# A change to a kernel

A Trainium2 kernel in raw Bass for eight cores. Each change is traced through the code before it is run; then its result is given, and at the end why.

## The inputs

From the reference program:

~~~python
D_MODEL = 1024
BATCH = 8
SEQ = 2048
DEPTH = 1
DEC_BATCH = 16
DEC_SEQ = 2048
MIX_WIDTH = D_MODEL
RET_WIDTH = MIX_WIDTH // 2
SSM_WIDTH = MIX_WIDTH - RET_WIDTH
RET_HEADS = 4
RET_HEAD_DIM = RET_WIDTH // RET_HEADS
RET_CHUNK = 128
ROPE_BASE = 10000.0
SSM_GROUP = 16
SSM_GROUPS = SSM_WIDTH // SSM_GROUP
SSM_STATE = 64
DT_MIN = 1e-3
DT_MAX = 1e-1
D_FF = 2816
CONV_WIDTH = 3
EPS = 1e-6
IN_WIDTH = 4 * RET_WIDTH + SSM_WIDTH
def setup_inputs(seed: int = 0) -> dict:
    key = jax.random.key(seed)
    ks = jax.random.split(key, 24)
    f32 = jnp.float32
    nrm = lambda k, s, sc: jax.random.normal(k, s, f32) * sc
    n_idx = jnp.arange(SSM_STATE, dtype=f32)
    sdir = (DEPTH, 2, SSM_GROUPS)
    return {
        "x_prompt": jax.random.normal(ks[0], (BATCH, SEQ, D_MODEL), f32),
        "x_sample": jax.random.normal(ks[1], (DEC_BATCH, DEC_SEQ, D_MODEL), f32),
        "norm_mix": 1.0 + nrm(ks[2], (DEPTH, D_MODEL), 0.02),
        "w_in": nrm(ks[3], (DEPTH, D_MODEL, IN_WIDTH), D_MODEL ** -0.5),
        "ret_gn_gain": 1.0 + nrm(ks[4], (DEPTH, RET_WIDTH), 0.02),
        "s5_lambda_re": -0.5 + nrm(ks[5], sdir + (SSM_STATE,), 0.01),
        "s5_lambda_im": math.pi * n_idx + nrm(ks[6], sdir + (SSM_STATE,), 0.01),
        "s5_log_dt": jax.random.uniform(ks[7], sdir, f32, math.log(DT_MIN), math.log(DT_MAX)),
        "s5_B_re": nrm(ks[8], sdir + (SSM_STATE, SSM_GROUP), (2 * SSM_GROUP) ** -0.5),
        "s5_B_im": nrm(ks[9], sdir + (SSM_STATE, SSM_GROUP), (2 * SSM_GROUP) ** -0.5),
        "s5_C_re": nrm(ks[10], sdir + (SSM_GROUP, SSM_STATE), SSM_STATE ** -0.5),
        "s5_C_im": nrm(ks[11], sdir + (SSM_GROUP, SSM_STATE), SSM_STATE ** -0.5),
        "s5_D": nrm(ks[12], (DEPTH, SSM_WIDTH), 1.0),
        "s5_glu_w": nrm(ks[13], (DEPTH, SSM_WIDTH, SSM_WIDTH), SSM_WIDTH ** -0.5),
        "s5_glu_b": nrm(ks[14], (DEPTH, SSM_WIDTH), 0.01),
        "w_out": nrm(ks[15], (DEPTH, MIX_WIDTH, D_MODEL), MIX_WIDTH ** -0.5),
        "norm_ffn": 1.0 + nrm(ks[16], (DEPTH, D_MODEL), 0.02),
        "w_up": nrm(ks[17], (DEPTH, D_MODEL, 2 * D_FF), D_MODEL ** -0.5),
        "conv_w": nrm(ks[18], (DEPTH, CONV_WIDTH, 2 * D_FF), CONV_WIDTH ** -0.5),
        "conv_b": nrm(ks[19], (DEPTH, 2 * D_FF), 0.01),
        "w_down": nrm(ks[20], (DEPTH, D_FF, D_MODEL), D_FF ** -0.5),
        "norm_final": 1.0 + nrm(ks[21], (D_MODEL,), 0.02),
    }
~~~

## The kernel

This version passes the check below. Parts that the changes do not touch are left out, as marked.

~~~python
import math
import contextlib
import numpy as np
import concourse.bass as bass
import concourse.mybir as mybir
from concourse.alu_op_type import AluOpType as ALU
from concourse.bass_utils import run_bass_kernel_spmd
F32 = mybir.dt.float32
BF16 = mybir.dt.bfloat16
AF = mybir.ActivationFunctionType
EPS = 1e-6
L = 2048
DM = 1024
NSEQ = 3
NCORES = 8
DFF = 2816
NCT = 22
LN_G = [math.log(1.0 - 2.0 ** (-5.0 - h)) for h in range(4)]
G256 = [math.exp(256.0 * lg) for lg in LN_G]
LNSC = math.log(128.0 ** -0.5)
TWO_PI = 2.0 * math.pi
MAGIC = 12582912.0
SIN_SCALE = 6.283185
WIN_COLS = 3584
WIN = 410
WINDOWS = [(a, min(a + WIN, L)) for a in range(0, L, WIN)]
GROUPS = [(0, 1), (2, 3), (4,)]
TILES = [range(0, 6), range(6, 12), range(12, 16)]
RING = 1024
NPAIR = NCT // 2
NWU = 3
SCAN = [("in", j) for j in range(1, 8)] + [("across", j) for j in range(1, 16)] + [("carry", j) for j in range(7)]
SCAN_AT = {(0, 0): range(0, 2), (0, 3): range(2, 3), (0, 6): range(3, 4), (0, 9): range(4, 5), (0, 13): range(5, 6), (0, 17): range(6, 7)}
# ... lines 34 to 36 left out
FS_AT = {(3, 12): 0, (3, 14): 1, (3, 16): 2, (3, 18): 3, (4, 2): 4, (4, 3): 5, (4, 4): 6, (4, 5): 7}
class Sig:
    def __init__(self, nc, st, name, counts, step=1):
        self.sem = st.enter_context(nc.semaphore(name))
        self.name = name
        self.step = step
        self.n = 0
        self.old = counts.get(name)
        self.now = {}
        counts[name] = self.now
    def __call__(self, *key):
        self.n += self.step
        self.now[key] = self.n
        return self.sem, self.step
    def __getitem__(self, key):
        if not isinstance(key, tuple):
            key = (key,)
        if self.old is None:
            return self.sem, 1
        return self.sem, self.old[key]
class Mem:
    def __init__(self, big, cap):
        self.big = big
        self.cap = cap
        self.top = 0
        self.hw = 0
    def alloc(self, nbytes, dt=BF16, pattern=None, **kw):
        nbytes = (nbytes + 63) // 64 * 64
        off = self.top
        self.top += nbytes
        self.hw = max(self.hw, self.top)
        assert self.top <= self.cap, ("SBUF overflow", self.top, self.cap)
        ap = self.big[:, off // 2:(off + nbytes) // 2]
        if dt is F32:
            ap = ap.bitcast(F32)
        if pattern is not None:
            ap = ap.rearrange(pattern, **kw)
        return ap
def emit(nc, counts):
    def din(name, shape, dt=F32):
        return nc.dram_tensor(name, list(shape), dt, kind="ExternalInput").ap()
    x_d = din("x", [NSEQ, L, DM])
    y_d = nc.dram_tensor("y", [NSEQ, L, DM], F32, kind="ExternalOutput").ap()
# ... lines 80 to 99 left out
    wI = nc.dram_tensor("wI_s", [128, 8 * WIN_COLS], BF16).ap()
    wG = nc.dram_tensor("wG_s", [512, 512], BF16).ap()
    wO = nc.dram_tensor("wO_s", [DM, DM], BF16).ap()
    wU = nc.dram_tensor("wU_s", [128, NPAIR * 4096], BF16).ap()
    wD = nc.dram_tensor("wD_s", [DFF, DM], BF16).ap()
    x1_d = nc.dram_tensor("x1_s", [NSEQ, L, DM], F32).ap()
    s5taps = nc.dram_tensor("s5taps_s", [16, 32 * 496], BF16).ap()
    s5sum = nc.dram_tensor("s5sum_s", [128, 16384], BF16).ap()
    s5far = nc.dram_tensor("s5far_s", [128, 16384], BF16).ap()
    CAP = 207 * 1024
    with contextlib.ExitStack() as st:
        big = st.enter_context(nc.sbuf_tensor("big", [128, CAP // 2], BF16))
        ph = [st.enter_context(nc.psum_tensor("ph%d" % i, [128, 1024], F32)) for i in range(4)]
        M = Mem(big, CAP)
        def sig(name, step=1):
            return Sig(nc, st, name, counts, step)
        def pbf(i):
            return ph[i // 2][:, i % 2 * 512:(i % 2 + 1) * 512]
        def pbb(i):
            return pbf(i).bitcast(BF16)
        H0, H1 = slice(0, 64), slice(64, 128)
        ident = M.alloc(256)
# ... lines 122 to 124 left out
        COS = M.alloc(4096)
        SINS = M.alloc(4096)
        Dm = M.alloc(4 * 384 * 4, F32, "p (h n) -> p h n", h=4)
        XI = M.alloc(4096, F32, "p (h n) -> p h n", h=4)
        ZFB = M.alloc(64, F32)
# ... lines 130 to 135 left out
        MPB = M.alloc(9 * 256, F32, "p (q r g) -> p q r g", q=9, r=2)
        stat = M.alloc(6 * 16 * 4, F32, "p (a i) -> p a i", a=6)
        MBASE = M.top
        def at(kb, nbytes, dt=BF16, pattern=None, **kw):
            M.top = MBASE + int(kb * 1024)
            return M.alloc(nbytes, dt, pattern, **kw)
        CE, CLSC, CMH = 0, 1, 2
# ... lines 143 to 165 left out
        EB = [M.alloc(2048, F32, "p (g t) -> p g t", g=32) for _ in range(2)]
        EC = [M.alloc(2048, F32, "p (g t) -> p g t", g=32) for _ in range(2)]
# ... lines 168 to 182 left out
        FB = [M.alloc(8192, BF16, "p (r m) -> p r m", r=2) for _ in range(2)]
        FC = [M.alloc(16384, F32, "p (r m) -> p r m", r=2) for _ in range(2)]
# ... lines 185 to 188 left out
        V = at(32, 16384, BF16, "p (i c) -> p i c", i=16)
# ... lines 190 to 192 left out
        UJ = at(48, 16384, BF16, "p (k g m) -> p k g m", k=2, g=32)
# ... lines 194 to 196 left out
        NX = 4
# ... lines 198 to 220 left out
        on = [M.alloc(2048, F32) for _ in range(2)]
        Fs = at(80, 16384, BF16, "p (m j) -> p m j", m=64)
        WFr = [at(96 + 16 * i, 16384, BF16, "p (g m) -> p g m", g=32) for i in range(2)]
        WX = at(48, 32 * 384 * 2, BF16, "p (g m) -> p g m", g=32)
        YJ = at(128.5, 16384, BF16, "p (t c) -> p t c", t=16)
# ... lines 226 to 230 left out
        hbs2 = [at(132 + 2 * i, 2048) for i in range(2)]
# ... lines 232 to 235 left out
        wdn = at(44, NCT * 2048, BF16, "p (c n) -> p c n", c=NCT)
        h2T = at(88, 32768, BF16, "p (k t) -> p k t", k=8)
        wup = [at(kb, 8192, BF16, "p (k v n) -> p k v n", k=8, v=2) for kb in (152.5, 132.5, 140.5)]
# ... lines 239 to 250 left out
        cv_o, cv_up, cv_dn, cv_g = sig("cv_o", 16), sig("cv_up", 16), sig("cv_dn", 16), sig("cv_g", 16)
# ... lines 252 to 260 left out
        p_grp, a_gs, v_r, g_rot, g_qf, g_qb = sig("p_grp"), sig("a_gs"), sig("v_r"), sig("g_rot"), sig("g_qf"), sig("g_qb")
        p_trk, a_K, p_kv, v_R, a_Rbf = sig("p_trk"), sig("a_K"), sig("p_kv"), sig("v_R"), sig("a_Rbf")
        p_sc, v_Sm, p_o, a_sq, p_mean = sig("p_sc"), sig("v_Sm"), sig("p_o"), sig("a_sq"), sig("p_mean")
        a_oln, a_ors, v_on, g_mixr, v_scan = sig("a_oln"), sig("a_ors"), sig("v_on"), sig("g_mixr"), sig("v_scan")
        g_fz, a_Fs, l_wx, l_wf = sig("g_fz"), sig("a_Fs"), sig("l_wx", 16), [sig("l_wf%d" % i, 16) for i in range(2)]
        p_y, a_YJ, v_YJ, p_try, a_yg = sig("p_y"), sig("a_YJ"), sig("v_YJ"), sig("p_try"), sig("a_yg")
        l_gluw, p_glu, a_gt, g_mixs, v_mixs = sig("l_gluw", 16), sig("p_glu"), sig("a_gt"), sig("g_mixs"), sig("v_mixs")
        l_wo, l_nf, l_xr = sig("l_wo", 16), sig("l_nf", 16), [sig("l_xr%d" % i, 16) for i in range(2)]
        p_op, v_x1, a_ss2, g_rs2, v_hb2 = sig("p_op"), sig("v_x1"), sig("a_ss2"), sig("g_rs2"), sig("v_hb2")
        p_tr2, a_h2T, st_x1 = sig("p_tr2"), sig("a_h2T"), [sig("st_x1%d" % i, 16) for i in range(3)]
        l_wup, l_wdn, l_nfb = [sig("l_wup%d" % i, 16) for i in range(NWU)], sig("l_wdn", 16), sig("l_nfb", 16)
        p_z, a_z, v_c1, v_c2 = sig("p_z"), sig("a_z"), sig("v_c1"), sig("v_c2")
        a_gl, g_aT, p_dn, v_x2, l_x1 = sig("a_gl"), sig("g_aT"), sig("p_dn"), sig("v_x2"), [sig("l_x1%d" % i, 16) for i in range(3)]
        a_ss3, g_rs3, v_yo, st_y = sig("a_ss3"), sig("g_rs3"), sig("v_yo"), [sig("st_y%d" % i, 16) for i in range(2)]
        UNIT_V, UNIT_U = 20480, 24576
        def unit_q(which, h):
            return (which * 4 + h) * 2048
        def unit_g(h):
            return 16384 + h * 1024
        def wI_unit(off, ncols):
            return wI[:, off:off + 8 * ncols].rearrange("p (k c) -> p k c", k=8)
        def w_in_cols(c0, ncols):
            return w_in_d.rearrange("(k p) c -> p k c", p=128)[:, :, c0:c0 + ncols]
        def done_by(a, v, n):
            return a if n % 2 == 0 else v
# ... lines 286 to 349 left out
        def sp_heads(sync, s):
            for h in range(1, 4):
                load_head(sync, s, h, "g")
                load_head(sync, s, h, "k")
                load_head(sync, s, h, "q")
# ... lines 355 to 368 left out
            sync.wait_ge(*p_try[s, 3, 1])
            sync.dma_start(out=nffnb, in_=nffn_d.partition_broadcast(128)).then_inc(*l_nf(s))
        def sp_outproj(sync, s):
            for i in range(17):
                if i < 16:
                    if i >= 2:
                        sync.wait_ge(*v_x1[s, i - 2, 1])
                    sync.dma_start(out=xt2[i % 2], in_=x_d[s, i * 128:(i + 1) * 128, :]).then_inc(*l_xr[i % 2](s, i))
                if i == 2:
                    if s == 0:
                        sync.wait_ge(*cv_dn[0])
                    sync.wait_ge(*v_mixs[s, 14])
                    sync.wait_ge(*g_mixs[s, 15])
                    sync.dma_start(out=wdn, in_=wD.rearrange("(c p) n -> p c n", p=128)).then_inc(*l_wdn(s))
                if i >= 1:
                    sync.wait_ge(*v_x1[s, i - 1, 1])
                    sync.dma_start(out=x1_d[s, (i - 1) * 128:i * 128, :], in_=x1[(i - 1) % 3]).then_inc(*st_x1[(i - 1) % 3](s, i - 1))
        def sp_ffn(sync, s):
            sync.wait_ge(*v_hb2[s, 15])
            sync.wait_ge(*p_tr2[s, 15])
            if s == 0:
                sync.wait_ge(*cv_up[NPAIR - 1, 1])
            def load_wup(gi, cp):
                n = gi * NPAIR + cp
                if n >= NWU:
                    pg, pc = divmod(n - NWU, NPAIR)
                    sync.wait_ge(*p_z[s, GROUPS[pg][-1], pc * 2 + 1, 1])
                sync.dma_start(out=wup[n % NWU].rearrange("p k v n -> p (k v n)"), in_=wU[:, cp * 4096:(cp + 1) * 4096]).then_inc(*l_wup[n % NWU](s, n))
            def load_x1(i):
                if i >= 3:
                    sync.wait_ge(*v_yo[s, i - 3])
                else:
                    sync.wait_ge(*st_x1[15 % 3][s, 15])
                    sync.wait_ge(*st_x1[14 % 3][s, 14])
                    sync.wait_ge(*st_x1[13 % 3][s, 13])
                sync.dma_start(out=x1[i % 3], in_=x1_d[s, i * 128:(i + 1) * 128, :]).then_inc(*l_x1[i % 3](s, i))
            def store_y(gi):
                for i in TILES[gi]:
                    sync.wait_ge(*v_yo[s, i])
                    sync.dma_start(out=y_d[s, i * 128:(i + 1) * 128, :], in_=yo[i % 2]).then_inc(*st_y[i % 2](s, i))
                    if i + 3 < 16:
                        load_x1(i + 3)
            for gi in range(len(GROUPS)):
                for cp in range(NWU):
                    load_wup(gi, cp)
                if gi == 0:
                    for i in range(3):
                        load_x1(i)
                    sync.dma_start(out=nfbc, in_=nfin_d.partition_broadcast(128)).then_inc(*l_nfb(s))
                else:
                    store_y(gi - 1)
                for cp in range(NWU, NPAIR):
                    load_wup(gi, cp)
            store_y(len(GROUPS) - 1)
        def pool_program(gpsimd):
            for k, v in cvals.items():
                gpsimd.memset(cst[:, k:k + 1], float(v)).then_inc(*c_cst(k))
            gpsimd.memset(identf, 0.0).then_inc(*c_pool("id0"))
            gpsimd.wait_ge(*c_pool["id0"])
            gpsimd.affine_select(out=identf, in_=identf, pattern=[[-1, 128]], compare_op=ALU.not_equal, fill=1.0, base=0,
                                 channel_multiplier=1).then_inc(*c_pool("identf"))
            gpsimd.memset(onesm, 1.0 / 128.0).then_inc(*c_pool("onesm"))
            gpsimd.iota(out=pidx[:, 0:1], pattern=[[0, 1]], base=0, channel_multiplier=1, allow_small_or_imprecise_dtypes=True).then_inc(*c_pool("pidx"))
            gpsimd.iota(out=lidx, pattern=[[1, 2048]], base=0, channel_multiplier=0, allow_small_or_imprecise_dtypes=True).then_inc(*c_pool("lidx"))
            gpsimd.iota(out=nd, pattern=[[1, 384]], base=-128, channel_multiplier=-1, allow_small_or_imprecise_dtypes=True).then_inc(*c_pool("nd"))
            gpsimd.iota(out=nidx, pattern=[[1, 256]], base=0, channel_multiplier=0, allow_small_or_imprecise_dtypes=True).then_inc(*c_pool("nidx"))
            gpsimd.dma_start(out=wI_unit(UNIT_V, 512), in_=w_in_cols(2560, 512)).then_inc(*cv_v(0))
            gpsimd.dma_start(out=wI_unit(UNIT_U, 512), in_=w_in_cols(3072, 512)).then_inc(*cv_u(0))
            for h in range(4):
                gpsimd.dma_start(out=wI_unit(unit_g(h), 128), in_=w_in_cols(2048 + h * 128, 128)).then_inc(*cv_h[h](0))
                gpsimd.dma_start(out=wI_unit(unit_q(1, h), 256), in_=w_in_cols(1024 + h * 256, 256)).then_inc(*cv_h[h](1))
                gpsimd.dma_start(out=wI_unit(unit_q(0, h), 256), in_=w_in_cols(h * 256, 256)).then_inc(*cv_h[h](2))
            gpsimd.wait_ge(*c_dve["pw"])
            for ri, PW in enumerate((PWr, PWi)):
                gpsimd.tensor_copy(out=EB[ri][H0, :, :], in_=PW[H0, 15::-1, :].rearrange("p q g -> p g q")).then_inc(*c_et("B", ri, 0))
                gpsimd.tensor_copy(out=EB[ri][H1, :, :], in_=PW[H1, 0:16, :].rearrange("p q g -> p g q")).then_inc(*c_et("B", ri, 1))
            for ri, PW in enumerate((PWr, PWi)):
                gpsimd.tensor_copy(out=EC[ri][H0, :, :], in_=PW[H0, 1:17, :].rearrange("p q g -> p g q")).then_inc(*c_et("C", ri, 0))
                gpsimd.tensor_copy(out=EC[ri][H1, :, :], in_=PW[H1, 16:0:-1, :].rearrange("p q g -> p g q")).then_inc(*c_et("C", ri, 1))
            for q in range(4):
                gpsimd.wait_ge(*a_sT[q, 3])
                gpsimd.dma_start(out=s5sum[:, q * 4096:(q + 1) * 4096], in_=stgB[q % 2]).then_inc(*st_sum[q % 2](q))
            gpsimd.dma_start(out=wO, in_=w_out_d).then_inc(*cv_o(0))
            gpsimd.dma_start(out=wG, in_=glu_w_d).then_inc(*cv_g(0))
            far_v = s5far.rearrange("p (r q m) -> p r q m", r=2, q=4)
            for q in range(4):
                gpsimd.wait_ge(*a_far[q, 1])
                gpsimd.dma_start(out=far_v[:, :, q, :], in_=stgC[q % 2]).then_inc(*st_far[q % 2](q))
            gpsimd.wait_ge(*a_tap[31])
            gpsimd.dma_start(out=s5taps, in_=taps[0:16, :, :].rearrange("p g m -> p (g m)")).then_inc(*st_tap(0))
            for s in range(NSEQ):
                for i in range(16):
                    rstd(gpsimd, a_ss[s, i], g_rs(s, i), 0, i)
                pool_heads(gpsimd, s)
                pool_glu(gpsimd, s)
                for i in range(16):
                    rstd(gpsimd, a_ss2[s, i], g_rs2(s, i), 2, i)
                pool_ffn(gpsimd, s)
        def rstd(gpsimd, squares, done, a, i):
            gpsimd.wait_ge(*squares)
            gpsimd.tensor_single_scalar(out=stat[:, a, i:i + 1], in_=stat[:, a, i:i + 1], scalar=EPS, op=ALU.add).then_inc(*g_eps(a, g_eps.n))
            gpsimd.wait_ge(g_eps.sem, g_eps.n)
            gpsimd.tensor_tensor(out=stat[:, a + 1, i:i + 1], in0=stat[:, a, i:i + 1], in1=cst[:, CMH:CMH + 1], op=ALU.pow).then_inc(*done)
        def convert_wup(gpsimd, cp, vg):
            dst = wU[:, cp * 4096:(cp + 1) * 4096].rearrange("p (k v n) -> p k v n", k=8, v=2)[:, :, vg, :]
            src = w_up_d.rearrange("(k p) n -> p k n", p=128)[:, :, vg * DFF + cp * 256:vg * DFF + (cp + 1) * 256]
            gpsimd.dma_start(out=dst, in_=src).then_inc(*cv_up(cp, vg))
        def pool_heads(gpsimd, s):
            for hh in range(5):
# ... lines 478 to 508 left out
        def pool_glu(gpsimd, s):
# ... lines 510 to 516 left out
            if s == 0:
                for c in range(2):
                    gpsimd.dma_start(out=wD[c * 1408:(c + 1) * 1408, :], in_=w_down_d[c * 1408:(c + 1) * 1408, :]).then_inc(*cv_dn(c - 1))
            for n in range(1, 16, 2):
                tb, ct = divmod(n, 4)
# ... lines 522 to 524 left out
        def pool_ffn(gpsimd, s):
            for gi, grp in enumerate(GROUPS):
                if gi > 0:
                    for i in TILES[gi - 1]:
                        rstd(gpsimd, a_ss3[s, i], g_rs3(s, i), 4, i)
                    gpsimd.wait_ge(*p_dn[s, TILES[gi - 1][-1]])
                for k, (c, w) in enumerate((c, w) for c in range(NCT) for w in grp):
                    a, b = WINDOWS[w]
# ... lines 533 to 535 left out
                    if cut < b:
                        inst = gpsimd.tensor_tensor(out=aT[:, c, 0:b - cut], in0=glb[k % 2][:, cut - a:b - a], in1=acc[k % 2][0][:, cut - a:b - a], op=ALU.mult)
                    inst.then_inc(*g_aT(s, w, c))
            for i in TILES[-1]:
                rstd(gpsimd, a_ss3[s, i], g_rs3(s, i), 4, i)
        def act_program(scalar):
            act_setup(scalar)
            for s in range(NSEQ):
                act_norm(scalar, s)
                act_u(scalar, s)
                act_heads(scalar, s)
                act_s5out(scalar, s)
                act_outproj(scalar, s)
                act_ffn(scalar, s)
        def act_setup(scalar):
# ... lines 551 to 565 left out
            for k in ("sin", "cos"):
                scalar.wait_ge(*c_dve[k + "_arg"])
                scalar.activation(out=ta if k == "sin" else tb_, in_=ta if k == "sin" else tb_, func=AF.Sin, scale=SIN_SCALE).then_inc(*c_act(k))
            for q in range(4):
                for b in range(4):
                    scalar.wait_ge(*p_sT[q, b])
                    if q >= 2 and b == 0:
                        scalar.wait_ge(*st_sum[q % 2][q - 2])
                    scalar.activation(out=stgB[q % 2][:, b * 1024:(b + 1) * 1024], in_=pbb(b), func=AF.Copy).then_inc(*a_sT(q, b))
            for q in range(4):
                for r in range(2):
                    scalar.wait_ge(*c_dve["C", q, r])
                    if q >= 2 and r == 0:
                        scalar.wait_ge(*st_far[q % 2][q - 2])
                    scalar.activation(out=stgC[q % 2][:, r, :], in_=FC[q % 2][:, r, :], func=AF.Copy).then_inc(*a_far(q, r))
                for gl in range(8):
                    g = q * 8 + gl
                    scalar.wait_ge(*p_tap[g])
                    scalar.activation(out=taps[0:16, g, :], in_=pbf(4 + g % 4)[0:16, 0:496], func=AF.Copy).then_inc(*a_tap(g))
        def act_norm(scalar, s):
            for i in range(18):
# ... lines 587 to 591 left out
                if i >= 2 and i % 2 == 0:
                    t = i - 2
                    scalar.wait_ge(*p_tr[s, t])
                    scalar.activation(out=hT[:, :, t * 128:(t + 1) * 128], in_=pbb(t % 2).rearrange("p (k t) -> p k t", k=8), func=AF.Copy).then_inc(*a_hT(s, t))
                if i >= 3 and i % 2 == 1:
                    t = i - 3
                    scalar.wait_ge(*p_v[s, t])
                    scalar.activation(out=V[:, t, :], in_=pbf(2 + t % 2), func=AF.Copy).then_inc(*a_V(s, t))
        def act_u(scalar, s):
            for t in range(0, 16, 2):
                scalar.wait_ge(*p_u[s, t])
                scalar.activation(out=UJ[:, t // 8, :, (t % 8) * 16:(t % 8 + 1) * 16], in_=pbf(4 + t % 4).rearrange("p (g c) -> p g c", g=32), func=AF.Copy).then_inc(*a_UJ(s, t))
                if t >= 10:
                    act_ub(scalar, s, t - 10)
# ... lines 606 to 609 left out
            for b in range(16):
                scalar.wait_ge(*p_sum[s, b])
                scalar.activation(out=Sxj[H0, :, b * 2:b * 2 + 2, :].rearrange("p r g j -> p g r j"), in_=pbf(4 + b % 4)[H0, :].rearrange("p (g r j) -> p g r j", g=2, r=2), func=AF.Copy).then_inc(*a_Sx(s, b))
        def act_ub(scalar, s, m):
            kh, g8 = divmod(m, 4)
            scalar.wait_ge(*p_tru[s, m, 0])
            scalar.activation(out=Ub[:, kh, g8 * 8:g8 * 8 + 4, :].rearrange("p g j -> p (g j)"), in_=pbf(m % 2 * 2), func=AF.Copy).then_inc(*a_Ub(s, m))
        def act_heads(scalar, s):
            for hh in range(5):
                for n in range(20):
                    if hh < 4 and n < 4:
                        scalar.wait_ge(*p_grp[s, hh, n])
                        scalar.activation(out=mixT[:, hh, n * 512:(n + 1) * 512], in_=pbf((hh * 20 + n) % 4), func=AF.Silu).then_inc(*a_gs(s, hh, n))
                    if hh > 0:
                        act_ret(scalar, s, hh - 1, n)
                    if (hh, n) in FS_AT:
                        act_fs(scalar, s, FS_AT[hh, n])
        def act_ret(scalar, s, h, n):
# ... lines 628 to 634 left out
            if 2 <= n < 9:
                r = n - 2
                scalar.wait_ge(*v_R[s, h, r])
                scalar.activation(out=Rbf[:, r, :, :].rearrange("p a e -> p (a e)"), in_=R32, func=AF.Copy).then_inc(*a_Rbf(s, h, r))
            if n in (11, 13, 15, 17):
                b4 = (n - 11) // 2
# ... lines 641 to 652 left out
        def act_fs(scalar, s, m):
            if m == 0:
                scalar.wait_ge(*v_scan[s, len(SCAN) - 1, 3])
            if m == 4:
                scalar.wait_ge(*p_grp[s, 3, 19])
            rows = slice(m // 2 * 16, m // 2 * 16 + 16)
            if m % 2 == 0:
                scalar.activation(out=Fs[H0, rows, 16:128], in_=Sxm[H0, rows, 0:112], func=AF.Copy).then_inc(*a_Fs(s, m, 0))
                scalar.activation(out=Fs[H0, rows, 1:16], in_=Sxm[H0, rows, 112:127], func=AF.Copy).then_inc(*a_Fs(s, m))
            else:
                scalar.activation(out=Fs[H1, rows, 0:112], in_=Sxm[H1, rows, 111::-1], func=AF.Copy).then_inc(*a_Fs(s, m, 0))
                scalar.activation(out=Fs[H1, rows, 112:127], in_=Sxm[H1, rows, 126:111:-1], func=AF.Copy).then_inc(*a_Fs(s, m))
        def act_s5out(scalar, s):
            for ct in range(5):
                for m in range(4):
                    if ct < 4 and m % 2 == 0:
                        n = ct * 4 + m
                        scalar.wait_ge(*p_y[s, n])
                        scalar.activation(out=YJ[:, :, n * 32:(n + 1) * 32].rearrange("p t (g c) -> p g t c", g=2),
                                          in_=pbf(n % 4).rearrange("p (g t c) -> p g t c", g=2, t=16), func=AF.Copy).then_inc(*a_YJ(s, n))
                    if ct > 0 and m >= 2:
                        th = m - 2
                        scalar.wait_ge(*p_try[s, ct - 1, th])
                        scalar.activation(out=yg[:, ct - 1, :].rearrange("p (j t) -> p j t", t=16)[:, :, th * 8:(th + 1) * 8],
                                          in_=ph[2 + th][:].rearrange("p (t j) -> p j t", t=8), func=AF.Gelu_apprx_tanh).then_inc(*a_yg(s, ct - 1, th))
            for n in range(16):
                ct = n % 4
                scalar.wait_ge(*p_glu[s, n])
                if n >= 4:
                    scalar.wait_ge(*(g_mixs if n % 2 else v_mixs)[s, n - 4])
                scalar.activation(out=gt[n % 4], in_=pbf(n % 4), func=AF.Sigmoid, bias=glub[:, ct:ct + 1]).then_inc(*a_gt(s, n))
        def act_outproj(scalar, s):
            for i in range(18):
                if i < 16:
                    scalar.wait_ge(*v_x1[s, i, 1])
                    if i > 0:
                        scalar.wait_ge(*a_ss2[s, i - 1])
                    scalar.activation(out=junk2, in_=x1[i % 3], func=AF.Square, scale=1.0 / 32.0, accum_out=stat[:, 2, i:i + 1]).then_inc(*a_ss2(s, i))
                if i >= 2:
                    t = i - 2
                    scalar.wait_ge(*p_tr2[s, t])
                    scalar.activation(out=h2T[:, :, t * 128:(t + 1) * 128], in_=pbb(4 + t % 2).rearrange("p (k t) -> p k t", k=8), func=AF.Copy).then_inc(*a_h2T(s, t))
        def act_ffn(scalar, s):
            if s == 0:
                scalar.wait_ge(*l_small["cw"][0])
                scalar.wait_ge(*l_small["cb"][0])
            def gelu(gi, k):
                grp = GROUPS[gi]
                c, w = k // len(grp), grp[k % len(grp)]
                a, b = WINDOWS[w]
                scalar.wait_ge(*v_c2[s, w, c, 1])
                if gi > 0 or k >= 2:
                    pg, pk = (gi, k - 2) if k >= 2 else (gi - 1, NCT * len(GROUPS[gi - 1]) - 2 + k)
                    scalar.wait_ge(*g_aT[s, GROUPS[pg][pk % len(GROUPS[pg])], pk // len(GROUPS[pg])])
                scalar.activation(out=glb[k % 2][:, 0:b - a], in_=acc[k % 2][1][:, 0:b - a], func=AF.Gelu_apprx_tanh).then_inc(*a_gl(s, w, c))
            def squares(gi):
                for i in TILES[gi]:
                    scalar.wait_ge(*v_x2[s, i])
                    if i > 0:
                        scalar.wait_ge(*a_ss3[s, i - 1])
                    scalar.activation(out=junk3, in_=x1[i % 3], func=AF.Square, scale=1.0 / 32.0, accum_out=stat[:, 4, i:i + 1]).then_inc(*a_ss3(s, i))
            for gi, grp in enumerate(GROUPS):
                for k, (c, w) in enumerate((c, w) for c in range(NCT) for w in grp):
                    a, b = WINDOWS[w]
                    off = 1 if a > 0 else 0
                    for vg in range(2):
                        ch = vg * NCT + c
                        scalar.wait_ge(*p_z[s, w, c, vg])
                        if vg == 0 and (gi > 0 or k >= 2):
                            pg, pk = (gi, k - 2) if k >= 2 else (gi - 1, NCT * len(GROUPS[gi - 1]) - 2 + k)
                            scalar.wait_ge(*g_aT[s, GROUPS[pg][pk % len(GROUPS[pg])], pk // len(GROUPS[pg])])
                        scalar.activation(out=acc[k % 2][vg][:, 0:b - a], in_=pbf((k % 2) * 2 + vg)[:, off:off + b - a], func=AF.Identity,
                                          scale=cw[:, ch, 1:2], bias=cb[:, ch:ch + 1]).then_inc(*a_z(s, w, c, vg))
                    if k > 0:
                        gelu(gi, k - 1)
                    if k == 1 and gi > 0:
                        squares(gi - 1)
                gelu(gi, NCT * len(grp) - 1)
            squares(len(GROUPS) - 1)
        def dve_program(vector):
            dve_rope_tables(vector)
            dve_s5_tables(vector)
            dve_s5_weights(vector)
            for s in range(NSEQ):
                dve_norm(vector, s)
                dve_u(vector, s)
                dve_heads(vector, s)
                dve_s5out(vector, s)
                dve_outproj(vector, s)
                dve_ffn(vector, s)
        def chained(vector, inst, *key):
            key = key or (c_dve.n,)
            inst.then_inc(*c_dve(*key))
            vector.wait_ge(c_dve.sem, c_dve.n)
# ... lines 747 to 749 left out
            chained(vector, ops.tensor_copy(out=ident, in_=identf), "ident")
# ... lines 751 to 764 left out
        def dve_rope_last(vector):
            ops = vector
            vector.wait_ge(*c_act["sin"])
            chained(vector, ops.tensor_scalar(out=SINS, in0=ta, scalar1=sgn[:, 0:1], scalar2=None, op0=ALU.mult))
            vector.wait_ge(*c_act["cos"])
            chained(vector, ops.tensor_copy(out=COS, in_=tb_), "rope")
        def dve_s5_tables(vector):
            ops = vector
            def tt(out, in0, in1, op, *key):
                chained(vector, ops.tensor_tensor(out=out, in0=in0, in1=in1, op=op), *key)
            def ts(out, in_, scalar, op):
                chained(vector, ops.tensor_single_scalar(out=out, in_=in_, scalar=scalar, op=op))
            def stt(out, in0, scalar, in1, op0, op1):
                chained(vector, ops.scalar_tensor_tensor(out=out, in0=in0, scalar=scalar, in1=in1, op0=op0, op1=op1))
            lr, li, dt, t0, t1, t2 = (sm[n] for n in ("lr", "li", "dt", "t0", "t1", "t2"))
            AR, AI = sm["AR"], sm["AI"]
# ... lines 781 to 811 left out
            def cmul(orr, oii, ar, ai, br, bi):
                k = ar.shape[1]
                bb, ib = br.unsqueeze(1).to_broadcast([128, k, 32]), bi.unsqueeze(1).to_broadcast([128, k, 32])
                tt(cA[:, 0:k, :], ar, bb, ALU.mult)
                tt(cB[:, 0:k, :], ai, ib, ALU.mult)
                tt(orr, cA[:, 0:k, :], cB[:, 0:k, :], ALU.subtract)
                tt(cA[:, 0:k, :], ar, ib, ALU.mult)
                tt(cB[:, 0:k, :], ai, bb, ALU.mult)
                tt(oii, cA[:, 0:k, :], cB[:, 0:k, :], ALU.add)
# ... lines 821 to 825 left out
            AR, AI = PWr[:, 1, :], PWi[:, 1, :]
# ... lines 827 to 847 left out
            def tt(out, in0, in1, op, *key):
                chained(vector, ops.tensor_tensor(out=out, in0=in0, in1=in1, op=op), *key)
            def bc_g(ap):
                return ap[:, 0:32].unsqueeze(2).to_broadcast([128, 32, 16])
            def v4(ap):
                return ap.rearrange("p (g t c) -> p g t c", g=8, t=16)
            def bX(ap, q):
                return ap[:, q * 8:(q + 1) * 8, :].unsqueeze(2).to_broadcast([128, 8, 16, 16])
            def bE(ap, q):
                return ap[:, q * 8:(q + 1) * 8, :].unsqueeze(3).to_broadcast([128, 8, 16, 16])
# ... lines 858 to 925 left out
        def dve_ub(vector, s, m):
            kh, g8 = divmod(m, 4)
            vector.wait_ge(*p_tru[s, m, 1])
            vector.tensor_copy(out=Ub[:, kh, g8 * 8 + 4:g8 * 8 + 8, :].rearrange("p g j -> p (g j)"), in_=pbf(m % 2 * 2 + 1)).then_inc(*v_Ub(s, m))
# ... lines 930 to 942 left out
        def dve_rot(vector, s, h, n):
            tb, part = divmod((n - 4) % 8, 2)
            ui = (n - 4) // 2
            dst, table = (r1, COS) if part == 0 else (r2, SINS)
            vector.wait_ge(*p_grp[s, h, n])
            if part == 0 and ui >= 2:
                vector.wait_ge(*g_rot[s, h, 1 - (ui - 2) // 4, (ui - 2) % 4])
            if part == 0 and ui < 2 and h > 0:
                vector.wait_ge(*g_rot[s, h - 1, 0, 2 + ui])
            vector.tensor_tensor(out=dst[ui % 2], in0=pbf((h * 20 + n) % 4), in1=table[:, tb * 512:(tb + 1) * 512], op=ALU.mult).then_inc(*v_r(s, h, n))
# ... lines 953 to 1002 left out
        def dve_s5out(vector, s):
            for n in range(1, 16, 2):
                vector.wait_ge(*p_y[s, n])
                vector.tensor_copy(out=YJ[:, :, n * 32:(n + 1) * 32].rearrange("p t (g c) -> p g t c", g=2),
                                   in_=pbf(n % 4).rearrange("p (g t c) -> p g t c", g=2, t=16)).then_inc(*v_YJ(s, n))
            for n in range(0, 16, 2):
                tb, ct = divmod(n, 4)
                tsl = slice(tb * 512, (tb + 1) * 512)
                vector.wait_ge(*a_gt[s, n])
                vector.tensor_tensor(out=mixT[:, 4 + ct, tsl], in0=gt[n % 4], in1=yg[:, ct, tsl], op=ALU.mult).then_inc(*v_mixs(s, n))
        def dve_outproj(vector, s):
            for i in range(17):
                if i < 16:
                    b = i % 2
                    if i >= 3:
                        vector.wait_ge(*st_x1[i % 3][s, i - 3])
                    for hf in range(2):
                        hsl = slice(hf * 512, (hf + 1) * 512)
                        vector.wait_ge(*p_op[s, i, hf])
                        vector.wait_ge(*l_xr[b][s, i])
                        vector.tensor_tensor(out=x1[i % 3][:, hsl], in0=pbf(b * 2 + hf), in1=xt2[b][:, hsl], op=ALU.add).then_inc(*v_x1(s, i, hf))
                if i > 0:
                    t = i - 1
                    if t == 0:
                        vector.wait_ge(*l_nf[s])
                    vector.wait_ge(*g_rs2[s, t])
                    if t >= 2:
                        vector.wait_ge(*p_tr2[s, t - 2])
                    vector.scalar_tensor_tensor(out=hbs2[t % 2], in0=x1[t % 3], scalar=stat[:, 3, t:t + 1], in1=nffnb, op0=ALU.mult, op1=ALU.mult).then_inc(*v_hb2(s, t))
        def dve_ffn(vector, s):
            if s == 0:
                vector.wait_ge(*l_small["cw"][0])
            def finish(gi):
                if gi == 0:
                    vector.wait_ge(*l_nfb[s])
                for i in TILES[gi]:
                    vector.wait_ge(*p_dn[s, i])
                    vector.wait_ge(*l_x1[i % 3][s, i])
                    for hf in range(2):
                        hsl = slice(hf * 512, (hf + 1) * 512)
                        inst = vector.tensor_tensor(out=x1[i % 3][:, hsl], in0=pbf(4 + (i % 2) * 2 + hf), in1=x1[i % 3][:, hsl], op=ALU.add)
                    inst.then_inc(*v_x2(s, i))
                    vector.wait_ge(*g_rs3[s, i])
                    if i >= 2:
                        vector.wait_ge(*st_y[i % 2][s, i - 2])
                    vector.scalar_tensor_tensor(out=yo[i % 2], in0=x1[i % 3], scalar=stat[:, 5, i:i + 1], in1=nfbc, op0=ALU.mult, op1=ALU.mult).then_inc(*v_yo(s, i))
            for gi, grp in enumerate(GROUPS):
                for k, (c, w) in enumerate((c, w) for c in range(NCT) for w in grp):
                    a, b = WINDOWS[w]
                    n = b - a
                    lo = 1 if a == 0 else 0
                    hi_ = n - 1 if b == L else n
                    off = 1 if a > 0 else 0
                    for vg in range(2):
                        A_ = acc[k % 2][vg]
                        vector.wait_ge(*a_z[s, w, c, vg])
                        vector.scalar_tensor_tensor(out=A_[:, lo:n], in0=pbf((k % 2) * 2 + vg)[:, off + lo - 1:off + n - 1], scalar=cw[:, vg * NCT + c, 0:1],
                                                    in1=A_[:, lo:n], op0=ALU.mult, op1=ALU.add).then_inc(*v_c1(s, w, c, vg))
                    for vg in range(2):
                        A_ = acc[k % 2][vg]
                        vector.wait_ge(*v_c1[s, w, c, vg])
                        vector.scalar_tensor_tensor(out=A_[:, 0:hi_], in0=pbf((k % 2) * 2 + vg)[:, off + 1:off + 1 + hi_], scalar=cw[:, vg * NCT + c, 2:3],
                                                    in1=A_[:, 0:hi_], op0=ALU.mult, op1=ALU.add).then_inc(*v_c2(s, w, c, vg))
                    if k == 1 and gi > 0:
                        finish(gi - 1)
            finish(len(GROUPS) - 1)
        def pe_program(tensor):
            pe_setup(tensor)
            for s in range(NSEQ):
                pe_norm(tensor, s)
                pe_u(tensor, s)
                pe_heads(tensor, s)
                pe_s5out(tensor, s)
                pe_outproj(tensor, s)
                pe_ffn(tensor, s)
        def pe_setup(tensor):
# ... lines 1079 to 1089 left out
            for g in range(32):
# ... lines 1091 to 1101 left out
                tensor.matmul(out[:, 240:256], lhsT=BBi[:, g, :], rhs=Cn_[:, g, :], start=False, stop=False)
                tensor.matmul(out[:, 240:256], lhsT=identf[0:16, 0:16], rhs=diagD[0:16, g, :], start=False, stop=True).then_inc(*p_tap(g))
        def pe_norm(tensor, s):
            if s > 0:
# ... lines 1106 to 1172 left out
        def pe_heads(tensor, s):
            tensor.wait_ge(*a_V[s, 14])
            tensor.wait_ge(*v_V[s, 15])
            for hh in range(5):
                for n in range(20):
                    if hh < 4:
                        pe_group(tensor, s, hh, n)
                    if hh > 0:
                        pe_ret(tensor, s, hh - 1, n)
# ... lines 1182 to 1199 left out
        def pe_ret(tensor, s, h, n):
# ... lines 1201 to 1252 left out
            if n in (13, 15, 17, 19):
# ... lines 1254 to 1257 left out
                else:
                    tensor.wait_ge(*v_R[s, h, 6])
                tensor.matmul(pbf(4), lhsT=onesm, rhs=sq[b4 % 2], start=True, stop=True).then_inc(*p_mean(s, h, b4))
        def pe_s5out(tensor, s):
            tensor.wait_ge(*v_r[s, 3, 19])
# ... lines 1263 to 1305 left out
        def pe_outproj(tensor, s):
# ... lines 1307 to 1309 left out
            for i in range(18):
                if i < 16:
                    b = i % 2
                    if i % 4 == 0:
                        tensor.wait_ge(*v_mixs[s, i + 2])
                        tensor.wait_ge(*g_mixs[s, i + 3])
                    for hf in range(2):
                        if i >= 2:
                            tensor.wait_ge(*v_x1[s, i - 2, hf])
                        for kt in range(8):
                            inst = tensor.matmul(pbf(b * 2 + hf), lhsT=mixT[:, kt, i * 128:(i + 1) * 128], rhs=wo[:, kt, hf * 512:(hf + 1) * 512], start=kt == 0, stop=kt == 7)
                        inst.then_inc(*p_op(s, i, hf))
                if i >= 2:
                    t = i - 2
                    tensor.wait_ge(*v_hb2[s, t])
                    if t >= 2:
                        tensor.wait_ge(*a_h2T[s, t - 2])
                    for kt in range(8):
                        inst = tensor.transpose(out=pbb(4 + t % 2)[:, kt * 128:(kt + 1) * 128], in_=hbs2[t % 2][:, kt * 128:(kt + 1) * 128], identity=ident)
                    inst.then_inc(*p_tr2(s, t))
        def pe_ffn(tensor, s):
            tensor.wait_ge(*a_h2T[s, 15])
            def down(gi):
                for i in TILES[gi]:
                    if i == 0:
                        tensor.wait_ge(*l_wdn[s])
                    if i >= 2:
                        tensor.wait_ge(*v_x2[s, i - 2])
                    if i == TILES[gi][0]:
                        tensor.wait_ge(*g_aT[s, GROUPS[gi][-1], NCT - 1])
                    p = (i * 128) % RING
                    for c in range(NCT):
                        for hf in range(2):
                            inst = tensor.matmul(pbf(4 + (i % 2) * 2 + hf), lhsT=aT[:, c, p:p + 128], rhs=wdn[:, c, hf * 512:(hf + 1) * 512], start=c == 0, stop=c == NCT - 1)
                    inst.then_inc(*p_dn(s, i))
            for gi, grp in enumerate(GROUPS):
                for k, (c, w) in enumerate((c, w) for c in range(NCT) for w in grp):
                    a, b = WINDOWS[w]
                    z0, z1 = max(a - 1, 0), min(b + 1, L)
                    n = gi * NPAIR + c // 2
                    if w == grp[0] and c % 2 == 0:
                        tensor.wait_ge(*l_wup[n % NWU][s, n])
                    for vg in range(2):
                        if gi > 0 or k >= 2:
                            pg, pk = (gi, k - 2) if k >= 2 else (gi - 1, NCT * len(GROUPS[gi - 1]) - 2 + k)
                            tensor.wait_ge(*v_c2[s, GROUPS[pg][pk % len(GROUPS[pg])], pk // len(GROUPS[pg]), vg])
                        for kt in range(8):
                            inst = tensor.matmul(pbf((k % 2) * 2 + vg)[:, 0:z1 - z0], lhsT=wup[n % NWU][:, kt, vg, (c % 2) * 128:(c % 2 + 1) * 128],
                                                 rhs=h2T[:, kt, z0:z1], start=kt == 0, stop=kt == 7)
                        inst.then_inc(*p_z(s, w, c, vg))
                    if k == 1 and gi > 0:
                        down(gi - 1)
            down(len(GROUPS) - 1)
# ... lines 1363 to 1368 left out
def build_program():
    counts = {}
    emit(bass.Bass("TRN2", target_bir_lowering=False), counts)
    nc = bass.Bass("TRN2", target_bir_lowering=False)
    emit(nc, dict(counts))
    return nc
def _prep_weights(inp):
# ... lines 1376 to 1378 left out
    def swap(w):
        w4 = w.reshape(DM, 4, 2, 64)
        return np.ascontiguousarray(w4[:, :, ::-1, :]).reshape(DM, 512)
    def inter(w):
        a = w.reshape(DM, 4, 1, 128)
        b = swap(w).reshape(DM, 4, 1, 128)
        return np.concatenate([a, b], axis=2).reshape(DM, 1024)
    w_in_a = np.ascontiguousarray(np.concatenate([inter(q), inter(k), g, v, u], axis=1))
    def col(vec, n):
        return np.ascontiguousarray(np.asarray(vec, f).reshape(n, 128).T)
# ... lines 1389 to 1391 left out
    def st2(a):
        return np.ascontiguousarray(a.transpose(0, 2, 1).reshape(128, 32))
# ... lines 1394 to 1398 left out
    def b2(B):
        return np.ascontiguousarray(B.transpose(0, 2, 1, 3).reshape(128, 512))
    def c2(C):
        return np.ascontiguousarray(C.transpose(0, 3, 1, 2).reshape(128, 512))
    dsk = np.asarray(inp["s5_D"], f)[0]
    drep = np.ascontiguousarray(np.tile(dsk.reshape(32, 16).T, (8, 1)))
# ... lines 1405 to 1424 left out
_CACHE = {}
# ... lines 1426 to 1442 left out
~~~

## The check

Each version is built for the chip and then run in the instruction-level simulator with its race detector on. The run must end, and the outputs must be finite and agree with the reference within bounds. A version can fail by a data race, a semaphore race, a deadlock, NaN or inf, wrong values, a read of memory that it has not written, or a refusal by the build. The simulator fills memory that was never written with NaN and refuses most reads of bytes that still belong to an earlier tile. The race detector takes semaphore waits and drains, with what follows from them, as order. Queue order serves between TensorE's matmuls and transposes, except in the row-tile case below; on another engine it does not order a compute instruction's write after an earlier compute instruction's read, whatever the distance. It also counts as data races, when nothing orders them, two engines on one PSUM bank and 32-partition quadrant, reads included; two matmuls from different row tiles of one tiling mode into one bank and quadrant; and two Pool instructions in which different Q7 cores both read or both write the same 16 partitions, the cores being counted from each operand's start partition. A wait on an engine's compute instruction covers its earlier compute instructions. Most reads of SBUF or PSUM bytes last written under another tensor's name are refused, padding included.

## Change 1, to the kernel above

~~~diff
--- before.py
+++ after.py
@@ -267,7 +267,7 @@
         l_gluw, p_glu, a_gt, g_mixs, v_mixs = sig("l_gluw", 16), sig("p_glu"), sig("a_gt"), sig("g_mixs"), sig("v_mixs")
         l_wo, l_nf, l_xr = sig("l_wo", 16), sig("l_nf", 16), [sig("l_xr%d" % i, 16) for i in range(2)]
         p_op, v_x1, a_ss2, g_rs2, v_hb2 = sig("p_op"), sig("v_x1"), sig("a_ss2"), sig("g_rs2"), sig("v_hb2")
-        p_tr2, a_h2T, st_x1 = sig("p_tr2"), sig("a_h2T"), [sig("st_x1%d" % i, 16) for i in range(3)]
+        l_h2T, st_x1 = [sig("l_h2T%d" % i, 16) for i in range(2)], [sig("st_x1%d" % i, 16) for i in range(3)]
         l_wup, l_wdn, l_nfb = [sig("l_wup%d" % i, 16) for i in range(NWU)], sig("l_wdn", 16), sig("l_nfb", 16)
         p_z, a_z, v_c1, v_c2 = sig("p_z"), sig("a_z"), sig("v_c1"), sig("v_c2")
         a_gl, g_aT, p_dn, v_x2, l_x1 = sig("a_gl"), sig("g_aT"), sig("p_dn"), sig("v_x2"), [sig("l_x1%d" % i, 16) for i in range(3)]
@@ -375,25 +375,28 @@
                         sync.wait_ge(*v_x1[s, i - 2, 1])
                     sync.dma_start(out=xt2[i % 2], in_=x_d[s, i * 128:(i + 1) * 128, :]).then_inc(*l_xr[i % 2](s, i))
                 if i == 2:
-                    if s == 0:
-                        sync.wait_ge(*cv_dn[0])
                     sync.wait_ge(*v_mixs[s, 14])
                     sync.wait_ge(*g_mixs[s, 15])
-                    sync.dma_start(out=wdn, in_=wD.rearrange("(c p) n -> p c n", p=128)).then_inc(*l_wdn(s))
+                    load_wup(sync, s, 0, 0)
+                if i >= 2:
+                    transpose_h2(sync, s, i - 2)
                 if i >= 1:
                     sync.wait_ge(*v_x1[s, i - 1, 1])
                     sync.dma_start(out=x1_d[s, (i - 1) * 128:i * 128, :], in_=x1[(i - 1) % 3]).then_inc(*st_x1[(i - 1) % 3](s, i - 1))
+        def transpose_h2(sync, s, t):
+            sync.wait_ge(*v_hb2[s, t])
+            for kt in range(8):
+                sync.dma_start(out=h2T[:, kt, t * 128:(t + 1) * 128], in_=hbs2[t % 2][:, kt * 128:(kt + 1) * 128], transpose=True).then_inc(*l_h2T[t % 2](s, t, kt))
+        def load_wup(sync, s, gi, cp):
+            n = gi * NPAIR + cp
+            if n >= NWU:
+                pg, pc = divmod(n - NWU, NPAIR)
+                sync.wait_ge(*p_z[s, GROUPS[pg][-1], pc * 2 + 1, 1])
+            elif s == 0 and n == 0:
+                sync.wait_ge(*cv_up[NPAIR - 1, 1])
+            sync.dma_start(out=wup[n % NWU].rearrange("p k v n -> p (k v n)"), in_=wU[:, cp * 4096:(cp + 1) * 4096]).then_inc(*l_wup[n % NWU](s, n))
         def sp_ffn(sync, s):
-            sync.wait_ge(*v_hb2[s, 15])
-            sync.wait_ge(*p_tr2[s, 15])
-            if s == 0:
-                sync.wait_ge(*cv_up[NPAIR - 1, 1])
-            def load_wup(gi, cp):
-                n = gi * NPAIR + cp
-                if n >= NWU:
-                    pg, pc = divmod(n - NWU, NPAIR)
-                    sync.wait_ge(*p_z[s, GROUPS[pg][-1], pc * 2 + 1, 1])
-                sync.dma_start(out=wup[n % NWU].rearrange("p k v n -> p (k v n)"), in_=wU[:, cp * 4096:(cp + 1) * 4096]).then_inc(*l_wup[n % NWU](s, n))
+            transpose_h2(sync, s, 15)
             def load_x1(i):
                 if i >= 3:
                     sync.wait_ge(*v_yo[s, i - 3])
@@ -409,16 +412,19 @@
                     if i + 3 < 16:
                         load_x1(i + 3)
             for gi in range(len(GROUPS)):
-                for cp in range(NWU):
-                    load_wup(gi, cp)
+                for cp in range(1 if gi == 0 else 0, NWU):
+                    load_wup(sync, s, gi, cp)
                 if gi == 0:
+                    if s == 0:
+                        sync.wait_ge(*cv_dn[0])
+                    sync.dma_start(out=wdn, in_=wD.rearrange("(c p) n -> p c n", p=128)).then_inc(*l_wdn(s))
                     for i in range(3):
                         load_x1(i)
                     sync.dma_start(out=nfbc, in_=nfin_d.partition_broadcast(128)).then_inc(*l_nfb(s))
                 else:
                     store_y(gi - 1)
                 for cp in range(NWU, NPAIR):
-                    load_wup(gi, cp)
+                    load_wup(sync, s, gi, cp)
             store_y(len(GROUPS) - 1)
         def pool_program(gpsimd):
             for k, v in cvals.items():
@@ -682,16 +688,12 @@
                     scalar.wait_ge(*(g_mixs if n % 2 else v_mixs)[s, n - 4])
                 scalar.activation(out=gt[n % 4], in_=pbf(n % 4), func=AF.Sigmoid, bias=glub[:, ct:ct + 1]).then_inc(*a_gt(s, n))
         def act_outproj(scalar, s):
-            for i in range(18):
+            for i in range(16):
                 if i < 16:
                     scalar.wait_ge(*v_x1[s, i, 1])
                     if i > 0:
                         scalar.wait_ge(*a_ss2[s, i - 1])
                     scalar.activation(out=junk2, in_=x1[i % 3], func=AF.Square, scale=1.0 / 32.0, accum_out=stat[:, 2, i:i + 1]).then_inc(*a_ss2(s, i))
-                if i >= 2:
-                    t = i - 2
-                    scalar.wait_ge(*p_tr2[s, t])
-                    scalar.activation(out=h2T[:, :, t * 128:(t + 1) * 128], in_=pbb(4 + t % 2).rearrange("p (k t) -> p k t", k=8), func=AF.Copy).then_inc(*a_h2T(s, t))
         def act_ffn(scalar, s):
             if s == 0:
                 scalar.wait_ge(*l_small["cw"][0])
@@ -1027,7 +1029,7 @@
                         vector.wait_ge(*l_nf[s])
                     vector.wait_ge(*g_rs2[s, t])
                     if t >= 2:
-                        vector.wait_ge(*p_tr2[s, t - 2])
+                        vector.wait_ge(*l_h2T[t % 2][s, t - 2, 7])
                     vector.scalar_tensor_tensor(out=hbs2[t % 2], in0=x1[t % 3], scalar=stat[:, 3, t:t + 1], in1=nffnb, op0=ALU.mult, op1=ALU.mult).then_inc(*v_hb2(s, t))
         def dve_ffn(vector, s):
             if s == 0:
@@ -1319,26 +1321,19 @@
                         for kt in range(8):
                             inst = tensor.matmul(pbf(b * 2 + hf), lhsT=mixT[:, kt, i * 128:(i + 1) * 128], rhs=wo[:, kt, hf * 512:(hf + 1) * 512], start=kt == 0, stop=kt == 7)
                         inst.then_inc(*p_op(s, i, hf))
-                if i >= 2:
-                    t = i - 2
-                    tensor.wait_ge(*v_hb2[s, t])
-                    if t >= 2:
-                        tensor.wait_ge(*a_h2T[s, t - 2])
-                    for kt in range(8):
-                        inst = tensor.transpose(out=pbb(4 + t % 2)[:, kt * 128:(kt + 1) * 128], in_=hbs2[t % 2][:, kt * 128:(kt + 1) * 128], identity=ident)
-                    inst.then_inc(*p_tr2(s, t))
         def pe_ffn(tensor, s):
-            tensor.wait_ge(*a_h2T[s, 15])
+            tensor.wait_ge(*l_h2T[0][s, 14, 7])
+            tensor.wait_ge(*l_h2T[1][s, 15, 7])
             def down(gi):
                 for i in TILES[gi]:
                     if i == 0:
                         tensor.wait_ge(*l_wdn[s])
                     if i >= 2:
                         tensor.wait_ge(*v_x2[s, i - 2])
-                    if i == TILES[gi][0]:
-                        tensor.wait_ge(*g_aT[s, GROUPS[gi][-1], NCT - 1])
                     p = (i * 128) % RING
                     for c in range(NCT):
+                        if i == TILES[gi][0]:
+                            tensor.wait_ge(*g_aT[s, GROUPS[gi][-1], c])
                         for hf in range(2):
                             inst = tensor.matmul(pbf(4 + (i % 2) * 2 + hf), lhsT=aT[:, c, p:p + 128], rhs=wdn[:, c, hf * 512:(hf + 1) * 512], start=c == 0, stop=c == NCT - 1)
                     inst.then_inc(*p_dn(s, i))
~~~

### Trace

1. The diff, hunk by hunk:
 - Signals: `p_tr2` and `a_h2T` go; `l_h2T` comes as two semaphores of step 16.
 - `sp_outproj`: the `wdn` load leaves trip 2 and `load_wup(sync, s, 0, 0)` takes its place; `transpose_h2(i - 2)` is added for i >= 2.
 - `transpose_h2`: eight DMA transposes of 128x128 bf16 from `hbs2[t % 2]` to `h2T`.
 - `load_wup`: moved outward; the `cv_up` wait now sits at s == 0, n == 0.
 - `sp_ffn`: the waits on `v_hb2[s, 15]` and `p_tr2[s, 15]` are replaced by `transpose_h2(sync, s, 15)`; the `wdn` load comes after `wup` slots 1 and 2.
 - `act_outproj`: the copies from banks 4 and 5 into `h2T` go.
 - `dve_outproj`: reuse of `hbs2` waits on `l_h2T[t % 2][s, t - 2, 7]`.
 - `pe_outproj`: the transposes go. `pe_ffn`: waits on both `l_h2T` finals; `down` waits on `g_aT` per c.

2. Is the DMA transpose a legal operand pair? It is issued from SP, bf16, with 128 partitions and an SBUF destination `h2T[:, kt, t*128:(t+1)*128]`. The Trainium skill's DMA page asks for HWDGE, a 2-byte dtype, partitions in multiples of 16, an SBUF destination and 32-byte alignment. `hbs2` starts at 132 KiB + `MBASE`, allocations are rounded to 64 bytes, and slices step 256 bytes. `in_[:, kt*128...]` is [token, feature] and becomes [feature, token], which is what `rhs=h2T[:, kt, z0:z1]` wants. All printed transposes come from SP, so one stream is involved. Nothing here objects.

3. Semaphore counts. Each t adds 8 x 16 = 128 to `l_h2T[t % 2]`. For t = 0 the final key is 128; t = 2 reaches 256. Could increments of t = 2 meet the wait for t = 0? Transposes of t = 2 are issued after `sync.wait_ge(*v_hb2[s, t])`, and DVE signals `v_hb2[2]` only after `vector.wait_ge(*l_h2T[t % 2][s, t - 2, 7])`, that is, 128 complete. The two never overlap. Only key 7 is ever waited on, so the total covers all eight DMAs. For the next sequence, PE waits on both finals before FFN, and everything after follows. Sound.

4. Deadlock in `sp_outproj`? Trip 2: load `xt2[0]` after `v_x1[0, 1]`, then mixs waits, then `v_hb2[0]`. DVE reaches `v_hb2[0]` in its trip 1 after `v_x1[1]`, whose `xt2[1]` load was issued in SP trip 1; `g_rs2[0]` needs ACT's `a_ss2[0]`, which needs `v_x1[0]`. Trip 9: `v_hb2[7]` follows `v_x1[8]`, which needs `st_x1` of tile 5, issued in SP trip 6, and `xt2` of tile 8, issued in trip 8. Trip 16: `v_hb2[14]` follows `v_x1[15]`, needing store 12 from trip 13. The last, `v_hb2[15]`, is in DVE trip 16. No cycle appears. The `cv_up` wait depends on Pool lines left out (`pool_heads`, `pool_glu`), which are not guessed at.

5. Early `wup[0]`, bytes 152.5 to 160.5 KiB. Who holds those bytes in outproj? The definitions of `yg`, `gt`, `xt2`, `x1`, `nffnb` are left out. The load follows `v_mixs[s, 14]` and `g_mixs[s, 15]`, so the readers of `yg` and `gt` are finished. Whether another outproj buffer sits there cannot be read from the printed lines.

6. `wup[1]` and `wup[2]`. `wup` is placed by `for kb in (152.5, 132.5, 140.5)`, 8192 bytes each, so slot 1 is 132.5 to 140.5 KiB. `hbs2 = [at(132 + 2 * i, 2048) for i in range(2)]` puts slot 0 at 132 to 134 and slot 1 at 134 to 136. Slot 1 of `wup` therefore covers 132.5 to 136 of the two `hbs2` buffers: 1.5 KiB of `hbs2[0]` and the whole of `hbs2[1]`.

 Question: what keeps the load off those bytes until the transposes have read them? Before, `sync.wait_ge(*p_tr2[s, 15])` did, since PE was the reader. That wait is gone. The new order on SP is: trip 16 issues eight transposes from `hbs2[0]` (t = 14); then `transpose_h2(sync, s, 15)` waits on `v_hb2[s, 15]` and issues eight from `hbs2[1]`; then `for cp in range(1 if gi == 0 else 0, NWU)` calls `load_wup(sync, s, 0, 1)`. In it n = 1, so `n >= NWU` is false (NWU = 3) and `s == 0 and n == 0` is false: no wait. The DMA into `wup[1]` is issued directly.

7. Does an earlier wait imply the transposes are complete? `v_hb2[15]` carries DVE's waits on `l_h2T` for t = 13 and, from its trip for tile 14, t = 12. Nothing for t = 14 or 15. The store waits name `v_x1` only. The only waits on `l_h2T[0][s, 14, 7]` and `l_h2T[1][s, 15, 7]` are PE's in `pe_ffn`, and SP does not wait on PE before `load_wup(0, 1)`; its first `p_z` wait is at n = 3.

 Can the shared queue serve instead? The Trainium skill's DMA page says that two DMAs through one queue are not ordered beyond each engine's descriptor starts and reads, and that nothing orders DMAs across the 16 engines; only the completion semaphore does. So the transposes' reads of `hbs2[1]` and the write into `wup[1]` are unordered: a write after read, open in every sequence, first in s = 0.

8. The remaining places. `h2T` (88 to 120 KiB) is written from trip 2, after both mixs waits, so `Fs` and `WFr` readers are past. In `pe_ffn`, banks 0 to 3 are rewritten after `l_h2T[15]`, hence after SP's wait on `v_hb2[15]` and all `v_x1` reads. `wdn` is loaded later than before, still after the mixs waits, and `down` waits on `l_wdn`. The per-c `g_aT` wait stands before each c's matmuls for the first tile of a group, and Pool completes c in ascending k, so later tiles inherit it. `ACT` and `DVE` in FFN start behind `p_z` and hence behind PE's transposes wait.

9. Weighing. The certain fault is the one of steps 6 and 7: `wup[1]` is loaded over `hbs2` while the transposes of t = 14 and 15 may still be reading it, with the old `p_tr2[s, 15]` wait dropped and nothing in its place. It needs no rare schedule for the race detector, since no semaphore path exists. Wrong values would be a later consequence. The forecast is a data race in SBUF, found at the end of the first sequence's output projection.

Verdict before the run: it fails with a data race (chance of passing: 5 in 100).

### Result

The version failed with a data race.

~~~text
RaceCondition: Single-core race (core 0)
WRITE(big) without proper synchronization with prior op READ(big) that updates l_h2T0 to 944, but this WRITE only waited on l_h2T0 >= 896. Both are SDMA packets (numbered per (queue, engine) ring, over the whole run, in the order their producers registered them): prior is packets on HWDGE queue of SP (qSPDynamicHW) engines 0,1,2,3,4,5,6,7,8,9,10,11,12,13,14,15 (#204 on engine 0); current is packets on HWDGE queue of SP (qSPDynamicHW) engines 0,1,2,3,4,5,6,7,8,9,10,11,12,13,14,15 (#219 on engine 0): the two DMAs spray these bytes over their engines differently (or the simulator does not know wh [cut]
Prior Instruction I-339 :  SP DmaTransposeAnt out=[dt.bfloat16@big_set+63136:[[105984, 128], [1, 128]]] in=[dt.bfloat16@big_set+80032:[[105984, 128], [1, 128]]] tile_src_rows=16 tile_src_cols=128  update:S[l_h2T0]+=16
Current Instruction I-356 :  SP DMACopy out=[dt.bfloat16@big_set+80032:[[105984, 128], [1, 4096]]] in=[dt.bfloat16@wU_s_set+4096:[[45056, 128], [1, 4096]]] queue=qSPDynamicHW mode=Copy oob_is_err=True cce_op=AluOpType.bypass single_packet=False ant_dge_precooked=True  update:S[l_wup1]+=16
~~~

## Trying a fix

Steps 6 and 7 found it: t = 14 ends `l_h2T0` at 1024, its `kt` = 2 transpose (I-339) at 944; the `wup[1]` load (I-356) inherits only 896, from t = 12. SP must await both final counts. The message is cut after its ring remark.

~~~diff
--- before.py
+++ after.py
@@ -398,4 +398,6 @@
         def sp_ffn(sync, s):
             transpose_h2(sync, s, 15)
+            sync.wait_ge(*l_h2T[0][s, 14, 7])
+            sync.wait_ge(*l_h2T[1][s, 15, 7])
             def load_x1(i):
                 if i >= 3:
~~~

Both waits name the full totals of the eight transposes of t = 14 and of t = 15, so every read of `hbs2` precedes the loads of `wup[1]` and `wup[2]`. SP has issued those transposes already, so no cycle arises, and no count changes. The remaining risk is a second race behind this one, in the FFN or a later sequence, perhaps in left-out lines. The printed FFN paths look ordered, so a pass is likely. Chance of passing: 87 in 100.

The patched version passed the check.

The pass confirms that the two waits close the race and that the simulator met no further fault; the patched version was not run on a chip. The patch cures the fault and keeps the change's DMA transposes and early `wup[0]` load. It gives up the overlap of the last transposes with the loads of `wup[1]`, `wup[2]`, `wdn`, the first `x1` tiles and `nfbc`. Of those whose places are printed (`wup[1]`, `wup[2]` and `wdn`), only `wup[1]` shares bytes with `hbs2`. The message breaks off inside its remark on the rings, not after it. No other printed place needs the same mend.

## Why change 1 failed

The deciding rule is on the Trainium skill's DMA page: a DMA is known to be finished once its full completion count has arrived, and without such a wait nothing orders DMAs across the 16 engines. Within one ring a later write does follow an earlier read, but the packets of these DMAs may lie on different engines.

Before the change, `sync.wait_ge(*p_tr2[s, 15])` put the load behind PE, then the reader of `hbs2`. A chip can be harmed too, by normalised activations overwritten with weights before they are transposed (not run).

The trace in hindsight. The forecast was right. Steps 6 and 7 decided it, and the message names t = 14, one of the two tiles the trace gave. Step 5 rested on left-out buffer placements, and step 4 left the `cv_up` wait open because of unseen Pool lines. The patched version keeps the early `wup[0]` load and passes, which settles both doubts for the simulator. It also keeps the per-c `g_aT` wait, which no run tested alone. The trace named no second fault, and the runs showed none.

To carry over. When a DMA transpose replaces an engine's read of a buffer, check that whatever next overwrites those bytes, under any overlapping name, is ordered after the transposes' full completion count, by its own wait or by one that it follows. Issue from the same queue is not enough where the packets may lie on different engines; only within one ring does a later write follow an earlier read.
